# A change to a kernel

A Trainium2 kernel in Tile. Each change is traced through the code before it is run; then its result is given, and at the end why.

## The inputs

From the reference program:

~~~python
D_MODEL = 1024
BATCH = 1
SEQ = 512
DEPTH = 2
GRID_W = 64
CTX_LEN = 256
HEAD_DIM = 64
N_HEADS = D_MODEL // HEAD_DIM
HEADS_A = N_HEADS // 2
HEADS_B = N_HEADS - HEADS_A
GQA_GROUP = 4
KV_A = HEADS_A // GQA_GROUP
KV_B = HEADS_B // GQA_GROUP
WINDOW = 128
Q_BLOCK = 128
HEADS_C = D_MODEL // (2 * HEAD_DIM)
FFN_HIDDEN = ((8 * D_MODEL // 3 + 255) // 256) * 256
ROPE_THETA = 10000.0
EPS = 1e-6
NEG_INF = -1e30
N_EVEN = (DEPTH + 1) // 2
N_ODD = DEPTH // 2
EVEN_IN = (HEADS_A + 2 * KV_A + HEADS_B + 2 * KV_B) * HEAD_DIM
EVEN_OUT = (HEADS_A + HEADS_B) * HEAD_DIM
ODD_IN = 3 * 2 * HEADS_C * HEAD_DIM
ODD_OUT = HEADS_C * 2 * HEAD_DIM
kernel_name = "hybrid_dit_window_axial_diff_prefix"
_drawn_inputs = setup_inputs
def setup_inputs(seed: int = 0) -> dict:
    key = jax.random.key(seed)
    ks = jax.random.split(key, 26)
    f32 = jnp.float32
    def nrm(k, shape, s):
        return jax.random.normal(k, shape, f32) * s
    def gain(k, shape):
        return 1.0 + 0.02 * jax.random.normal(k, shape, f32)
    D, F, d = D_MODEL, FFN_HIDDEN, HEAD_DIM
    return {
        "x": nrm(ks[0], (BATCH, SEQ, D), 1.0),
        "c": nrm(ks[1], (BATCH, D), 1.0),
        "ctx": nrm(ks[2], (BATCH, CTX_LEN, D), 1.0),
        "c_ctx": nrm(ks[3], (D,), 1.0),
        "mod_w": nrm(ks[4], (DEPTH, D, 6 * D), 0.5 * D ** -0.5),
        "mod_b": nrm(ks[5], (DEPTH, 6 * D), 0.02),
        "norm_mix_w": gain(ks[6], (DEPTH, D)),
        "norm_ffn_w": gain(ks[7], (DEPTH, D)),
        "ev_w_in": nrm(ks[8], (N_EVEN, D, EVEN_IN), D ** -0.5),
        "ev_w_out": nrm(ks[9], (N_EVEN, EVEN_OUT, D), EVEN_OUT ** -0.5),
        "ev_qn_a": gain(ks[10], (N_EVEN, d)),
        "ev_kn_a": gain(ks[11], (N_EVEN, d)),
        "ev_qn_b": gain(ks[12], (N_EVEN, d)),
        "ev_kn_b": gain(ks[13], (N_EVEN, d)),
        "ev_sink_a": nrm(ks[14], (N_EVEN, HEADS_A), 0.5),
        "od_w_in": nrm(ks[15], (N_ODD, D, ODD_IN), D ** -0.5),
        "od_w_out": nrm(ks[16], (N_ODD, ODD_OUT, D), ODD_OUT ** -0.5),
        "od_qn": gain(ks[17], (N_ODD, d)),
        "od_kn": gain(ks[18], (N_ODD, d)),
        "od_lq1": nrm(ks[19], (N_ODD, d), 0.1),
        "od_lk1": nrm(ks[20], (N_ODD, d), 0.1),
        "od_lq2": nrm(ks[21], (N_ODD, d), 0.1),
        "od_lk2": nrm(ks[22], (N_ODD, d), 0.1),
        "od_subln": gain(ks[23], (N_ODD, 2 * d)),
        "ffn_w_in": nrm(ks[24], (DEPTH, D, 2 * F), D ** -0.5),
        "ffn_w_out": nrm(ks[25], (DEPTH, F, D), F ** -0.5),
    }
def setup_inputs(seed=0):
    import zlib
    import numpy as np
    out = dict(_drawn_inputs(seed))
    spreads = {}
    factors = {'norm_mix_w': 8.0,
     'norm_ffn_w': 6.625,
     'ev_qn_a': 8.0,
     'ev_kn_a': 8.0,
     'ev_qn_b': 8.0,
     'ev_kn_b': 8.0,
     'ev_sink_a': 8.0,
     'od_qn': 8.0,
     'od_kn': 8.0,
     'od_lq1': 8.0,
     'od_lk1': 8.0,
     'od_lq2': 37.516,
     'od_lk2': 8.0,
     'od_subln': 197.35}
    for name, (base, spread) in spreads.items():
        noise = np.random.default_rng([zlib.crc32(name.encode()), seed]).standard_normal(out[name].shape)
        drawn = base * np.exp(spread * noise) if base else spread * noise
        out[name] = __import__('jax').numpy.asarray(drawn.astype(out[name].dtype))
    for name, factor in factors.items():
        out[name] = (out[name] * factor).astype(out[name].dtype)
    return out
~~~

## The kernel

This version passes the check below. Parts that the changes do not touch are left out, as marked.

~~~python
import math
from contextlib import ExitStack
import numpy as np
import concourse.bass as bass
import concourse.tile as tile
from concourse import mybir
from concourse._compat import with_exitstack
F32 = mybir.dt.float32
F32R = mybir.dt.float32r
BF16 = mybir.dt.bfloat16
AF = mybir.ActivationFunctionType
ALU = mybir.AluOpType
AX = mybir.AxisListType
AP = bass.AP
P = 128
D = 1024
KT = D // P
SEQ = 512
CTX = 256
NT = (SEQ + CTX) // P
NTX = SEQ // P
TOK = SEQ + CTX
HD = 64
FFN = 2816
NF = FFN // P
# ... lines 26 to 29 left out
CTX_FIRST = (4, 5, 0, 1, 2, 3)
# ... lines 31 to 40 left out
    return AP(ap.tensor, ap.offset + step, dims[:-1] + [[2 * step, n // 2], [-step, 2]])
def bc(ap, pos, n):
    dims = [list(d) for d in ap.ap]
    return AP(ap.tensor, ap.offset, dims[:pos] + [[0, n]] + dims[pos:])
def dram_rows(ap, n=P):
    return AP(ap.tensor, ap.offset, [[0, n]] + [list(d) for d in ap.ap])
@with_exitstack
def backbone(es: ExitStack, tc: tile.TileContext, x, c, ctx, c_ctx, mod_w, mod_b, norm_mix_w, norm_ffn_w,
             ev_w_in, ev_w_out, ev_qn_a, ev_kn_a, ev_qn_b, ev_kn_b, ev_sink_a,
             od_w_in, od_w_out, od_qn, od_kn, od_lq1, od_lk1, od_lq2, od_lk2, od_subln,
             ffn_w_in, ffn_w_out, consts, masks, rope, out):
    nc = tc.nc
    PSUM = bass.MemoryType.PSUM
# ... lines 54 to 62 stand in the diff
        marks[ins.ins.engine] = ins.ins
        return ins
    def behind_marks():
        stack = ExitStack()
        for ins in marks.values():
            stack.enter_context(tc.issue_after(ins))
        return stack
    def phase_pool(name, side="left"):
        return tc.tile_pool(name=name, bufs=1, side=side, reuse_waits="tile")
    class Pool:
        def __init__(self, name, side="left"):
            self.cm = phase_pool(name, side)
            self.pool = self.cm.__enter__()
        def close(self):
            self.cm.__exit__(None, None, None)
    def raw_tile(shape, name):
        return keep.tile(shape, F32, name=name, tag="raw", bufs=2)
    def acc_tile(name, n=512, one=None):
        if one is None:
            one = turn["acc"] = 1 - turn["acc"]
        return p_1.tile([P, 512], F32, name=name, tag=f"acc{one}")[:, :n]
    def tr_tile(name, shape, dt=F32, one=None):
        if one is None:
            one = turn["tr"] = 1 - turn["tr"]
        return p_1.tile(shape, dt, name=name, tag=f"tr{one}")
    def f32(ap):
        return ap.bitcast(F32)
# ... lines 90 to 92 left out
    rows = start.pool.tile([48, P], F32, name="rows")
    nc.scalar.dma_start(rows[0:8, :], c.rearrange("o (k p) -> (o k) p", p=P))
    nc.scalar.dma_start(rows[8:16, :], c_ctx.rearrange("(k p) -> k p", p=P))
    nc.scalar.dma_start(rows[16:32, :], norm_mix_w.rearrange("l (k p) -> (l k) p", p=P))
    nc.scalar.dma_start(rows[32:48, :], norm_ffn_w.rearrange("l (k p) -> (l k) p", p=P))
# ... lines 98 to 101 left out
    nc.scalar.copy(identr, ident)
    identb = cp.tile([P, P], BF16, name="identb")
    nc.scalar.copy(identb, ident)
# ... lines 105 to 107 left out
    nc.scalar.copy(maskb, mk)
    neghalf = cp.tile([P, 8], F32, name="neghalf")
    nc.gpsimd.memset(neghalf, -0.5)
    nc.scalar.activation(rows[0:16, :], rows[0:16, :], AF.Silu)
    pcol = tr_tile("pcol", [P, 48])
    nc.tensor.transpose(pcol, rows, ident[0:48, 0:48])
    cols = cp.tile([P, 48], F32, name="cols")
    nc.vector.tensor_copy(cols, pcol)
    pb = tr_tile("pb", [P, 96])
    nc.tensor.transpose(pb, brows, ident[0:96, 0:96])
    bcol = cp.tile([P, 2, 6, KT], F32, name="bcol")
    nc.vector.tensor_copy(bcol.rearrange("p l j k -> p (l j k)"), pb)
    s_pad = cp.tile([P, KT, 32], F32, name="s_pad")
    nc.gpsimd.memset(s_pad, 0.0)
    nc.vector.tensor_copy(s_pad[:, :, 0:2], cols[:, 0:16].rearrange("p (i k) -> p k i", i=2))
# ... lines 123 to 128 left out
    modc = [cp.tile([P, 6, KT, 2], F32, name=f"modc{l}") for l in range(2)]
    aff = [cp.tile([P, 2, KT, 2], F32, name=f"aff{l}") for l in range(2)]
    def mod_chunk(l, part, n, new_tile, pool, bank, wide=None, room=("modr", 1)):
        width, pieces = 256, 2
        c0 = part * D + n * width
        ps = p_1.tile([P, width], F32, name="mod", tag=bank) if wide is None else \
            wide.tile([P, 1024], F32, name="mod", tag="sc")[:, :width]
        kp = KT // pieces
        ws = []
        for pc in range(pieces):
# ... lines 139 to 141 left out
            ws.append(w)
        for i, k in enumerate([*range(kp, KT), *range(kp)]):
            j = i % 4
            nc.tensor.matmul(ps[32 * j:32 * j + 32, :], s_pad[:, k, :], ws[k // kp][:, k % kp, :],
                             start=i < 4, stop=i >= 4, tile_position=(0, 32 * j))
        r = pool.tile([P, width], F32, name="modr", tag=room[0], bufs=room[1])
        nc.scalar.copy(r, ps)
# ... lines 149 to 156 left out
    def mod_chunks_by_pool(chunks, pool):
        width = 256
        all_accs = []
        for l, part, n, streams in chunks:
            c0 = part * D + n * width
            accs = [pool.tile([P, width], F32, name="ma", tag="ma", bufs=4) for _ in range(streams)]
            for pc in range(2):
# ... lines 164 to 166 left out
                for i, acc in reversed(list(enumerate(accs))):
                    pr = pool.tile([P, 4, width], F32, name="modp", tag="mp", bufs=1) if i else w
                    for k in range(4):
                        kk = 8 * i + 4 * pc + k
                        nc.scalar.activation(pr[:, k], w[:, k], AF.Copy, scale=cols[:, kk:kk + 1])
# ... lines 172 to 177 left out
            all_accs.extend(accs)
        ps = tr_tile("modrow", [P, width])
        for j, acc in enumerate(all_accs):
# ... lines 181 to 184 left out
        nc.scalar.copy(r[:32 * m], ps[:32 * m])
        ps = tr_tile("modcol", [P, 2, m])
# ... lines 187 to 193 left out
    def add_mod(l, part, k0, k1, ps, streams):
        mc = modc[l][:, part, k0:k1, 0:streams]
        nc.vector.tensor_tensor(mc, ps, bc(bcol[:, l, part, k0:k1], 2, streams), ALU.add)
        if part in (1, 4):
            f = 0 if part == 1 else 1
            w0 = 16 + 16 * f + 8 * l
            nc.vector.scalar_tensor_tensor(aff[l][:, f, k0:k1, 0:streams], mc, 1.0,
                                           bc(cols[:, w0 + k0:w0 + k1], 2, streams), ALU.add, ALU.mult)
    def gate_row(l, part, i, pool, bank=None):
        ps = tr_tile("gps", [KT, P])
        nc.tensor.transpose(ps, modc[l][:, part, :, i], ident)
        row = small.tile([KT, P], F32, name="grow", tag="grow", bufs=2)
        nc.vector.tensor_copy(row, ps)
        mem = dram.tile([KT, P], F32, name="gmem", tag="gmem", bufs=2)
        nc.sync.dma_start(mem, row)
        g = pool.tile([P, D], F32, name=f"g{i}", tag=f"g{i}")
        nc.sync.dma_start(g, dram_rows(mem.rearrange("k p -> (k p)")))
        return g
# ... lines 212 to 222 left out
    def norm_steps(t, xt, l, f, pool, tags=(("nh", 2), ("nhc", 2)), room=None):
# ... lines 224 to 232 left out
        hi, lo = tile_T(0, t), tile_T(1, t)
# ... lines 234 to 248 left out
        for _ in norm_steps(*args, **kw):
# ... lines 250 to 256 left out
    def unit(pool, views, shape, bufs, name, sub=None, new_tile=raw_tile):
        raw = new_tile(shape, name + "r")
        for dst, src in views(raw):
            nc.sync.dma_start(dst, src)
        if callable(pool):
            hi, lo = pool(shape)
        else:
            p_hi, p_lo = pool if isinstance(pool, tuple) else (pool, pool)
            hi = p_hi.tile(shape, F32R, name=name + "h", tag="whi", bufs=bufs)
            lo = p_lo.tile(shape, F32R, name=name + "l", tag="wlo", bufs=bufs)
# ... lines 267 to 356 left out
    def residual(xt, ps, g, n, pool=None, eng=nc.vector, rb=2):
# ... lines 358 to 360 left out
    def split(pool, src, shape, tag, bufs):
        hi = pool.tile(shape, F32R, name=tag + "h", tag=tag + "h", bufs=bufs)
        lo = pool.tile(shape, F32R, name=tag + "l", tag=tag + "l", bufs=bufs)
# ... lines 364 to 366 left out
    def weights0(b, wp, sub, new_tile=raw_tile):
        qc, kc, vc = ((b * 256, 512 + 64 * b, 640 + 64 * b) if b < 2 else
                      (768 + (b - 2) * 256, 1280 + 64 * (b - 2), 1408 + 64 * (b - 2)))
        ws = []
# ... lines 371 to 417 left out
    def attend0(b, t, state, o_t, sink, negsink, mp):
# ... lines 419 to 438 left out
        for hp in range(2):
# ... lines 440 to 442 left out
            for hh in range(2):
                sc = p_sc.tile([P, 1024], F32, name="sc", tag="sc")
# ... lines 445 to 463 left out
                es_ = small.tile([P, 2], F32, name="es", tag="es")
# ... lines 465 to 511 left out
    def in_proj1(h, tabs, wp, st, wh, qp):
        wc, tb = tabs
        ws = []
# ... lines 515 to 566 left out
    def attend1(h, t, state, o_t, nlam, subln, mp):
# ... lines 568 to 571 left out
        for a in range(2):
            sc = p_sc.tile([P, 1024], F32, name="sc", tag="sc")
# ... lines 574 to 614 left out
    class OutProj:
        def __init__(self, l, units, o_t, xs):
            self.l, self.units, self.ws, self.o_t, self.xs, self.g = l, units, [], o_t, xs, {}
# ... lines 618 to 620 left out
        def weights(self, n=KT, behind=True):
            with behind_marks() if behind else ExitStack():
                self.ws.extend(w for _, w in zip(range(n), self.units))
        def operand(self, t, k0=0, k1=KT):
            ohi, olo = tile_T(0, t), tile_T(1, t)
            if self.l == 0:
                self.xs[t] = load_x(t)
                nc.scalar.copy(ohi, self.o_t[t])
                nc.gpsimd.tensor_sub(olo, self.o_t[t], f32(ohi))
                return
            while k0 < k1:
# ... lines 632 to 636 left out
                nc.scalar.copy(ohi[:, ks], pt)
                nc.vector.tensor_sub(olo[:, ks], pt, f32(ohi[:, ks]))
                k0 += m
            if k1 == KT:
                self.xs[t] = load_x(t, True)
        def some(self, ps, t, n, ks, first, last):
            ohi, olo = tile_T(0, t), tile_T(1, t)
            for k in ks:
                a, b = (z[:, n * 512:(n + 1) * 512] for z in self.ws[k])
                nc.tensor.matmul(ps, ohi[:, k, :], a, start=k == first, stop=False)
                nc.tensor.matmul(ps, ohi[:, k, :], b, start=False, stop=False)
                self.at = nc.tensor.matmul(ps, olo[:, k, :], a, start=False, stop=k == last)
        def begin(self, t, n, bank, ks=range(KT)):
            ps = acc_tile("ops", one=bank)
            self.some(ps, t, n, ks, ks[0], None)
            return ps
        def end(self, ps, t, n, ks, pool=None, add=nc.vector):
            self.some(ps, t, n, ks, None, ks[-1])
            residual(self.xs[t], ps, self.g[0 if t < NTX else 1], n, pool, add, 1)
        def sum(self, t, n, bank=None, pool=None, add=nc.vector, ks=range(KT)):
            ps = acc_tile("ops", one=bank)
            self.some(ps, t, n, ks, ks[0], ks[-1])
            residual(self.xs[t], ps, self.g[0 if t < NTX else 1], n, pool, add, 1)
        def sums(self, t, bank=None, pool=None, add=nc.vector, order=(range(KT), range(KT))):
            for n in range(2):
                self.sum(t, n, bank, pool, add, order[n])
        def last_sums(self, t):
            ohi, olo = tile_T(0, t), tile_T(1, t)
            ps = p_sc.tile([P, 1024], F32, name="ops", tag="sc")
            for k in range(KT):
                for x, j, q in ((ohi, 0, 0), (ohi, 1, 1), (olo, 0, 2)):
                    for n in range(2):
                        c = slice(n * 512, (n + 1) * 512)
                        nc.tensor.matmul(ps[:, c], x[:, k, :], self.ws[k][j][:, c],
                                         start=k == 0 and q == 0, stop=k == KT - 1 and q == 2)
            for n in range(2):
                residual(self.xs[t], ps[:, n * 512:(n + 1) * 512], self.g[0 if t < NTX else 1], n)
    def ffn(l, xs, ntok, wp, fp, done, mods=()):
        n_tok = ntok * P
        segs = [(0, SEQ)] + ([(SEQ, TOK)] if ntok > NTX else [])
        first_segs = segs if ntok > NTX else [(0, SEQ // 2), (SEQ // 2, SEQ)]
        g = None
        wo, hid = [], []
        for p in range(NF // 2):
            def w_in(c0, name):
                res = []
                for u in range(2):
                    def views(raw, u=u):
                        yield raw, ffn_w_in[l, u * 512:(u + 1) * 512, c0:c0 + 256].rearrange(
                            "(j p) n -> p j n", p=P)
                    res.append(unit(wp[0].pool, views, [P, 4, 256], 4, name))
                return res
            wg, wu = w_in(p * 256, "wg"), w_in(FFN + p * 256, "wu")
            for j in range(2):
                def views(raw, j=j):
                    yield raw, ffn_w_out[l, (2 * p + j) * P:(2 * p + j + 1) * P, :]
                wo.append(unit(wp[1].pool, views, [P, D], 4, "wd"))
            def half(j, w, ps, sgs):
                for sg in sgs:
                    for k in range(KT):
                        whi, wlo = (z[:, k % 4, j * P:(j + 1) * P] for z in w[k // 4])
                        for a, b, q in ((whi, 0, 0), (whi, 1, 1), (wlo, 0, 2)):
                            for s0, s1 in sg:
                                nc.tensor.matmul(ps[:, s0:s1], a, cols_T(b, s0, s1)[:, k, :],
                                                 start=k == 0 and q == 0, stop=k == KT - 1 and q == 2)
            def places():
                if ntok > NTX:
                    return [p_sc.tile([P, 1024], F32, name=name, tag="sc")[:, :n_tok] for name in ("pg", "pu")]
                both = p_sc.tile([P, 1024], F32, name="pgu", tag="sc")
                return both[:, :SEQ], both[:, SEQ:]
            ps = []
            if p == 0 and ntok == NTX:
                ps = [places() for j in range(2)]
                for s in first_segs:
                    for j in range(2):
                        for w, z in zip((wg, wu), ps[j]):
                            half(j, w, z, [[s]])
            for j in range(2):
                if not (p == 0 and ntok == NTX):
                    ps.append(places())
                    if p == 0 and j == 0:
                        for s in first_segs:
                            for w, z in zip((wg, wu), ps[j]):
                                half(j, w, z, [[s]])
                    else:
                        for w, z in zip((wg, wu), ps[j]):
                            half(j, w, z, [segs])
                pg, pu = ps[j]
                sg = fp.tile([P, n_tok], F32, name="sg", tag="sg", bufs=1)
                nc.scalar.activation(sg, pg, AF.Silu)
                nc.vector.tensor_mul(pu, sg, pu)
                hid.append(split(fp, pu, [P, n_tok], "hd", 4))
            for i, mod in enumerate(mods[0] if p == 0 and mods else ()):
                mod_chunk(*mod, lambda shape, name: fp.tile(shape, F32, name=name, tag="mw", bufs=2), fp, f"tr{i % 2}", room=("ma", 4))
            if p and mods and mods[p]:
                mod_chunks_by_pool(mods[p], fp)
            if g is None:
                g = [gate_row(l, 5, i, fp) for i in range(2 if ntok > NTX else 1)]
            if p == NF // 2 - 2:
# ... lines 736 to 738 left out
            for t in CTX_FIRST[:ntok] if ntok > NTX else range(ntok):
                for n in range(2):
                    if whole and t == CTX_FIRST[0]:
                        ps = tr_tile("dps", [P, 512])
                    elif whole:
# ... lines 744 to 750 left out
                        nc.tensor.matmul(ps, hh, a, start=j == 0, stop=False)
                        nc.tensor.matmul(ps, hh, b, start=False, stop=False)
                        nc.tensor.matmul(ps, hl, a, start=False, stop=j == nj - 1)
                    residual(xs[t], ps, g[0 if t < NTX else 1], n)
                    if p == NF // 2 - 1:
                        done(t, n)
            wo, hid = [], []
    class Pinned:
        def __init__(self, eng):
            self.eng = eng
        def __getattr__(self, name):
            op = getattr(self.eng, name)
# ... lines 763 to 769 stand in the diff
        pe, dve, act, pool = (Pinned(e) for e in (nc.tensor, nc.vector, nc.scalar, nc.gpsimd))
        sub, add = ALU.subtract, ALU.add
        first_hid = [fp.tile([P, SEQ], F32R, name=f"hd{z}", tag=f"hd{z}", bufs=4) for z in "hl"]
        def load(f):
            raws = []
            for up in range(2):
                raw = fp.tile([P, KT, P], F32, name="wr", tag="wr", bufs=4)
                c0 = up * FFN + f * P
                nc.sync.dma_start(raw, wf[:, c0:c0 + P].rearrange("(j p) n -> p j n", p=P))
                raws.append((raw[:, :half], raw[:, half:]))
            return raws
        def block():
            return [new_blocks(z) for z in "hl"]
        def halves(raw, a=nc.scalar, v=nc.vector):
            hi, lo = block()
            a.copy(hi, raw)
            v.tensor_sub(lo, raw, f32(hi))
            return hi, lo
        def product(out, a, b, start=True, stop=True, eng=pe):
            for k in range(half):
                for x, y, q in ((a[0], b[0], 0), (a[0], b[1], 1), (a[1], b[0], 2)):
                    eng.matmul(out, x[:, k, :], y[:, k, :], start=start and k == 0 and q == 0,
                               stop=stop and k == half - 1 and q == 2)
        b11, b12, b21, b22 = ([hT[z][0][:, k * half:(k + 1) * half, c * cols:(c + 1) * cols] for z in range(2)]
# ... lines 794 to 806 stand in the diff
            yield
            v.tensor_sub(lo, pu, f32(hi))
            hid.append((hi, lo))
        def first_pair():
            ws, ps = [], []
            for f in range(2):
                ws.append([[halves(r) for r in raw] for raw in load(f)])
                ps.append(places())
            for c, bs in enumerate(((b11, b21), (b12, b22))):
# ... lines 816 to 822 stand in the diff
            nc.sync.dma_start(raw, ffn_w_out[l, f * P:(f + 1) * P, :])
            yield
            hi, lo = new_down("h"), new_down("l")
            act.copy(hi, raw)
            wd.append((hi, lo))
            for c in range(2):
                yield
                s = slice(c * 512, (c + 1) * 512)
                dve.tensor_sub(lo[:, s], raw[:, s], f32(hi[:, s]))
        def group(t, n, keep):
            turn["sum"] = (turn["sum"] + 1) % 4
            ps = p_1.tile([P, 512], F32, name="dps", tag=("acc0", "tr0", "acc1", "tr1")[turn["sum"]])
            for j in range(2):
                down_part(ps, hid[j], wd[j], t, n, j == 0, j == 1)
            acc = xs[t][:, n * 512:(n + 1) * 512]
            if keep:
                act.copy(acc, ps)
            yield
            if not keep:
                dve.tensor_add(acc, acc, ps)
# ... lines 843 to 848 left out
        def end(gen):
            for _ in gen:
                pass
        class Context:
            def terms(self):
                self.t1, self.t2, self.t3 = (room() for room in rooms)
                f1, f2 = (raw_tile([P, half, cols], f"tf{i}") for i in range(2))
                f3, f4 = (fp.tile([P, half, cols], F32, name=f"tf{i}", tag="wr", bufs=4) for i in (2, 3))
                for eng, t, terms in ((pool, f3, ((b22[0], b12[0], sub), (None, b22[1], add), (None, b12[1], sub))),
                                      (dve, f1, ((b12[0], b11[0], sub), (None, b12[1], add), (None, b11[1], sub))),
                                      (dve, f2, ((b22[0], f1, sub), (None, b22[1], add))),
                                      (dve, f4, ((b21[0], f2, sub), (None, b21[1], add)))):
                    for a, b, op in terms:
                        eng.tensor_tensor(t, t if a is None else f32(a), f32(b), op)
                self.raws = (f2, f1, f3)
                self.f4 = f4
            def split(self):
                for t, raw in zip((self.t2, self.t1, self.t3), self.raws):
                    act.copy(t[0], raw)
                    dve.tensor_sub(t[1], raw, f32(t[0]))
            def split_last(self):
                self.t4 = b12
# ... lines 871 to 883 stand in the diff
            def sums2(self):
                self.r2 = self.combine(self.r1, self.a11, sub)
            def sums3(self):
# ... lines 887 to 1004 stand in the diff
        ps2 = plain(w2)
        tt.terms()
# ... lines 1007 to 1067 stand in the diff
                done(t, n)
    class Pairs:
        def __init__(self):
            self.new = self.last = None
        def push(self, gen):
            self.flush()
            self.new, self.last = gen, self.new
            next(gen)
            if self.last:
                next(self.last)
        def step(self):
            next(self.new)
            self.flush()
        def flush(self):
            for _ in self.last or ():
                pass
            self.last = None
        def end(self):
            self.flush()
            for _ in self.new:
                pass
    class Staggered:
        def __init__(self):
            self.last = ()
        def push(self, gen):
            next(gen)
            self.flush()
            self.last = gen
        def flush(self):
            for _ in self.last:
                pass
            self.last = ()
    def start_tile(shape, name):
        return start.pool.tile(shape, F32, name=name, tag="mw", bufs=6)
    def start_mod(n):
        for part in range(2):
            mod_chunk(0, part, n, raw_tile if n == 3 and part == 0 else start_tile, start.pool, f"acc{part}", p_sc)
    wp = Pool("mw0", "right")
    xs = {t: load_x(t) for t in CTX_FIRST[:2]}
    start_mod(0)
    start_mod(1)
    xs.update({t: load_x(t) for t in CTX_FIRST[2:]})
    xT = start.pool.tile([P, KT, TOK], F32, name="xT")
    for t in CTX_FIRST:
        h = start.pool.tile([P, D], F32, name="nh", tag="nh", bufs=2)
        ss = small.tile([P, 1], F32, name="nss", tag="nss")
        nc.scalar.activation(h, xs[t], AF.Square, accum_out=ss)
        nc.vector.tensor_scalar(h, xs[t], rsqrt(ss, 1, 1.0 / D, "n"), None, ALU.mult)
        for g in range(2):
# ... lines 1117 to 1119 left out
            nc.scalar.copy(xT[:, 4 * g:4 * g + 4, t * P:(t + 1) * P], pt)
    start_mod(2)
    start_mod(3)
    for k in range(KT):
        for i, (s0, s1) in ((1, (SEQ, TOK)), (0, (0, SEQ))):
            nc.vector.tensor_scalar(xT[:, k, s0:s1], xT[:, k, s0:s1], aff[0][:, 0, k, i:i + 1],
                                    modc[0][:, 0, k, i:i + 1], ALU.mult, ALU.add)
        for s0, s1, ks in ((SEQ, TOK, slice(k - 1, k + 1)), (0, SEQ, slice(k, k + 1))):
            if s0 == 0 or k % 2:
                hi, lo = (cols_T(j, s0, s1)[:, ks, :] for j in range(2))
                nc.scalar.copy(hi, xT[:, ks, s0:s1])
                (nc.gpsimd if s0 else nc.vector).tensor_sub(lo, xT[:, ks, s0:s1], f32(hi))
    mods = [(0, part, n) for part in (2, 3, 4) for n in range(4)]
    ws = weights0(0, wp.pool, None, start_tile)
# ... lines 1134 to 1137 left out
    at = Pool("mix0")
# ... lines 1139 to 1144 left out
    proj = in_proj0(0, ws, tabs, wq.pool, even.pool, wq.pool)
    state = next(proj)
    for _ in proj:
        pass
    o_t = [keep.tile([P, KT, P], F32, name=f"o{t}", tag="xo", bufs=6) for t in range(NT)]
    att = Pairs()
    for b in range(4):
        order = CTX_FIRST if b < 3 else tuple(range(NT))
        att.push(attend0(b, order[0], state, o_t, sink, negsink, at.pool))
        proj = None
        if b < 3:
            if b == 1:
                tables0(1, tabs, wp.pool)
            ws = weights0(b + 1, wp.pool, nc.gpsimd.tensor_sub)
            proj = in_proj0(b + 1, ws, tabs, wq.pool, (even if b % 2 else odd).pool, (wq if b % 2 else odd).pool)
            nxt = next(proj)
        if b == 3:
# ... lines 1162 to 1165 left out
            ws = [Pool("w0u", "right"), Pool("w0d", "right")]
            opa = Pool("opa")
            xs = [None] * NT
            oproj = OutProj(0, out_units([z.pool for z in ws], ev_w_out), o_t, xs)
            oproj.gates(2, opa.pool, 0)
        for t in order:
            for hp in range(2):
                if hp == 1:
                    att.step()
                elif t != order[0]:
# ... lines 1176 to 1180 left out
                if b == 3 and hp == 0 and t == 2:
                    room = [z[:, 0] for z in ctx_room([P, 1, KT, P], F32, "nroom")]
# ... lines 1183 to 1187 left out
                if b == 3 and 2 <= t <= 4:
                    if hp == 0:
                        norm = norm_steps(t - 2, xs[t - 2], 0, 1, None, room=room)
                        next(norm)
                    else:
                        for _ in norm:
                            pass
            if proj:
                with tc.high_priority(60):
                    next(proj)
            for _ in range(MODS0[b] if t % 2 or not proj else 0):
                if mods:
                    mod_chunk(*mods.pop(0), raw_tile, at.pool, "acc0")
        state = nxt
    att.end()
# ... lines 1203 to 1209 left out
    for t in range(3, NT):
        norm_hT(t, xs[t], 0, 1, op.pool)
    op.close()
    fp = Pool("ffn0")
    def done0(t, n):
        if n == 0:
            return
        if t < NTX:
            nc.sync.dma_start(out[0, t * P:(t + 1) * P, :], xs[t])
        norm_hT(t, xs[t], 1, 0, fp.pool, (("mw", 2), ("mp", 1)))
    rest = [(1, part, n, 2 if part < 2 else 1) for part in range(6) for n in range(4)]
    mods = [[(0, 5, n) for n in range(4)]]
    for n in MODS1:
        mods.append(rest[:n])
        rest = rest[n:]
    ffn(0, xs, NT, ws, fp.pool, done0, mods)
    ws[1].close()
    ws[0].close()
# ... lines 1228 to 1234 left out
    fp.close()
    woe = Pool("woe")
    at = Pool("mix1")
# ... lines 1238 to 1243 left out
    def stream():
        for h in range(8):
            proj = in_proj1(h, tabs, wp.pool, states[(7 - h) % 3].pool, wh, at.pool)
            state[h] = next(proj)
            yield from proj
    tiles = stream()
    emitted = 0
    def emit(n):
        nonlocal emitted
        while emitted < min(n, 8 * NT):
            next(tiles)
            emitted += 1
    emit(NT)
    xs = [None] * NTX
    early = []
    def in_ctx_room(shape):
        if not early:
            early.extend(ctx_room([P, 2, D], F32R, "woc"))
        both = early.pop(0)
# ... lines 1263 to 1266 left out
    def units1():
        subs = (by_pieces, by_pieces, by_pieces, by_pieces, None, nc.gpsimd.tensor_sub, None, nc.gpsimd.tensor_sub)
        for k in range(KT):
            def views(raw, k=k):
                yield raw, od_w_out[0, k * P:(k + 1) * P, :]
            yield unit(out_pool(k), views, [P, D], 2 if k < 2 else 4, "wo", subs[k])
    oproj = OutProj(1, units1(), o_t, xs)
    def norm1(t):
        norm_hT(t, xs[t], 1, 1, opa.pool, tags=(("nh", 2), ("nhc", 2)))
    for h in range(8):
        for t in range(NTX):
# ... lines 1278 to 1280 left out
            if h == 6 and t == 3:
                oproj.operand(0, 0, 7)
                ps = oproj.begin(0, 0, 0, range(4))
                with tc.issue_after(oproj.at.ins):
                    next(tiles)
            if h == 7 and t == 0:
# ... lines 1287 to 1292 left out
                w1.append(Pool("w1u", "right"))
# ... lines 1294 to 1296 left out
                with tc.high_priority(-1000):
                    oproj.some(ps, 0, 0, range(4, 7), None, None)
            if h == 7 and t == 1:
                oproj.operand(0, 7, KT)
                oproj.operand(1, 0, 7)
                with tc.high_priority(-1000):
                    oproj.end(ps, 0, 0, [7], opa.pool, nc.gpsimd)
            if h == 7 and t == 2:
                oproj.operand(1, 7, KT)
# ... lines 1306 to 1310 left out
    oproj.operand(2, 7, KT)
    oproj.operand(3)
    norm1(0)
    oproj.sums(1, 0, opa.pool, nc.gpsimd)
    norm1(1)
    oproj.sums(2, 0, opa.pool, nc.gpsimd)
    norm1(2)
    oproj.sums(3, None, None, nc.vector, (range(KT), [4, 5, 6, 7, 0, 1, 2, 3]))
    norm1(3)
    opa.close()
    states[0].close()
    at.close()
    woe.close()
    w1.pop().close()
# ... lines 1325 to 1330 stand in the diff
                rooms.extend(ctx_room([P, 2, KT // 2, SEQ // 2], F32R, "tc"))
# ... lines 1332 to 1342 stand in the diff
def _constants():
    k = np.zeros((P, C_N), np.float32)
    p = np.arange(P)
    k[:, C_ID:C_ID + P] = np.eye(P)
    k[:, C_S2] = p % 32 == 0
    k[:, C_S2 + 1] = p % 32 == 1
    k[:, C_ONE:C_ONE + P] = 1.0
    k[:, C_S4:] = p[:, None] == 32 * np.arange(4)
    t = np.arange(SEQ)
    nf = HD // 4
    inv = np.float32(THETA) ** (-np.arange(nf, dtype=np.float32) / np.float32(nf))
    ang = np.concatenate([(t // GRID_W).astype(np.float32)[:, None] * inv,
                          (t % GRID_W).astype(np.float32)[:, None] * inv], axis=-1).astype(np.float32)
    cos, sin = np.cos(ang), np.sin(ang)
    r = np.empty((SEQ, 2, HD), np.float32)
# ... lines 1358 to 1369 left out
_OUTS = [((1, SEQ, D), "float32")]
def kernel(**inputs):
# ... lines 1372 to 1378 left out
    for name in _INS:
        a = np.ascontiguousarray(inputs[name])
        arrays[f"in_{name}_dram"] = a
        args.append(nc.dram_tensor(f"in_{name}_dram", a.shape, _mybir.dt.from_np(a.dtype), kind="ExternalInput").ap())
    for i, (shape, dtype) in enumerate(_OUTS):
        dt = _mybir.dt.from_np(np.dtype(dtype))
        args.append(nc.dram_tensor(f"out_{i}_dram", shape, dt, kind="ExternalOutput").ap())
# ... lines 1386 to 1390 left out
~~~

## The check

Each version is built for the chip and then run in the instruction-level simulator with its race detector on. The run must end, and the outputs must be finite and agree with the reference within bounds. A version can fail by a data race, a semaphore race, a deadlock, NaN or inf, wrong values, a read of memory that it has not written, or a refusal by the build. The simulator fills memory that was never written with NaN and refuses most reads of bytes that still belong to an earlier tile. Tile gives a tile its slot at its first write; tiles of one tag take their slots in the order in which the code first writes them, while other ready work may be reordered; a deadlock over slots is found when the kernel is built.

## Change 1, to the kernel above

~~~diff
--- before.py
+++ after.py
@@ -54,9 +54,10 @@
     cp = es.enter_context(tc.tile_pool(name="cp", bufs=1))
     keep = es.enter_context(tc.tile_pool(name="keep", bufs=1))
     small = es.enter_context(tc.tile_pool(name="small", bufs=6))
-    p_sc = es.enter_context(tc.tile_pool(name="p_sc", bufs=2, space=PSUM))
     dram = es.enter_context(tc.tile_pool(name="dram", bufs=1, space=bass.MemoryType.DRAM))
     p_1 = es.enter_context(tc.tile_pool(name="p_1", bufs=1, space=PSUM))
+    sc_pool = tc.tile_pool(name="p_sc", bufs=2, space=PSUM, reuse_waits="tile")
+    p_sc = sc_pool.__enter__()
     turn = {"acc": 0, "tr": 0, "sum": 0}
     marks = {}
     def mark(ins):
@@ -763,7 +764,7 @@
             def issue(*args, **kw):
                 return tc.keep_in_program_order(op(*args, **kw))
             return issue
-    def ffn_by_blocks(l, xs, new_blocks, new_down, fp, rooms, done):
+    def ffn_by_blocks(l, xs, p_fb, new_blocks, new_down, fp, rooms, done):
         half = KT // 2
         cols = SEQ // 2
         wf = ffn_w_in[l]
@@ -794,13 +795,12 @@
                               for k in range(2) for c in range(2))
         rows = [[hT[z][0][:, k * half:(k + 1) * half, :SEQ] for z in range(2)] for k in range(2)]
         def places():
-            ps = p_sc.tile([P, 1024], F32, name="pgu", tag="sc")
-            return ps, ps.rearrange("p (r c) -> p r c", c=cols)
+            return [p_fb.tile([P, SEQ], F32, name=n, tag=n) for n in ("pu", "pg")]
         def hidden(ps, a=nc.scalar, v=nc.vector, tiles=None):
             sg = fp.tile([P, SEQ], F32, name="sg", tag="sg", bufs=1)
-            a.activation(sg, ps[:, SEQ:], AF.Silu)
+            a.activation(sg, ps[1], AF.Silu)
             yield
-            pu = ps[:, :SEQ]
+            pu = ps[0]
             hi, lo = tiles or [fp.tile([P, SEQ], F32R, name=f"hd{z}", tag=f"hd{z}", bufs=4) for z in "hl"]
             v.tensor_mul(pu, sg, pu)
             a.copy(hi, pu)
@@ -816,7 +816,8 @@
                 for f in range(2):
                     for up in range(2):
                         for k in range(2):
-                            product(ps[f][1][:, (0 if up else 2) + c], ws[f][up][k], bs[k], k == 0, k == 1, nc.tensor)
+                            product(ps[f][0 if up else 1][:, c * cols:(c + 1) * cols], ws[f][up][k], bs[k],
+                                    k == 0, k == 1, nc.tensor)
             return ps
         def down(f):
             raw = raw_tile([P, D], "wdr")
@@ -871,13 +872,15 @@
                 act.copy(b12[0], self.f4)
                 dve.tensor_sub(b12[1], self.f4, f32(b12[0]))
         tt = Context()
+        todo, made = [], []
         class Weights:
             def __init__(self, f):
                 (self.a11, self.a12), (self.a21, self.a22) = load(f)
-                self.w = []
+                self.w = [None] * 7
             def combine(self, a, b, op):
                 r = fp.tile([P, half, P], F32, name="ws", tag="ws", bufs=4)
-                pool.tensor_tensor(r, a, b, op)
+                for k in range(0, half, 2):
+                    pool.tensor_tensor(r[:, k:k + 2], a[:, k:k + 2], b[:, k:k + 2], op)
                 return r
             def sums1(self):
                 self.r1 = self.combine(self.a21, self.a22, add)
@@ -887,118 +890,156 @@
                 self.r3 = self.combine(self.a11, self.a21, sub)
             def sums4(self):
                 self.r4 = self.combine(self.a12, self.r2, sub)
-            def hi(self):
-                name, eng = (("a11", dve), ("r2", pool), ("r1", pool), ("r3", dve), ("a12", dve),
-                             ("a22", dve), ("r4", dve))[len(self.w)]
-                raw = getattr(self, name)
-                hi, lo = block()
-                act.copy(hi, raw)
-                self.w.append((hi, lo, raw, eng))
-            def lo(self, i):
-                hi, lo, raw, eng = self.w[i]
-                eng.tensor_sub(lo, raw, f32(hi))
-        def by_blocks(w, nxt, after, dn, groups, last):
-            ps, z = places()
-            e, b, a, c = (z[:, i] for i in range(4))
-            q, u, v, ww = (fp.tile([P, cols], F32, name=n, tag=n, bufs=1) for n in "quvw")
-            gen = iter(groups)
-            open_group = []
-            def sum_group():
-                g = next(gen, None)
-                if g is not None:
-                    next(g)
-                    open_group.append(g)
-            def add_group():
-                if open_group:
-                    end(open_group.pop())
-            def hi():
-                if nxt:
-                    nxt.hi()
-            def lo(i):
-                if nxt:
-                    nxt.lo(i)
-            product(a, w.w[0], b11)
-            if nxt:
-                nxt.sums3()
+        def hi():
+            if todo:
+                w, i = todo.pop(0)
+                raw = getattr(w, ("a11", "r2", "r1", "r3", "a12", "a22", "r4")[i])
+                w.w[i] = block()
+                act.copy(w.w[i][0], raw)
+                made.append((w.w[i], raw, i in (1, 2)))
+        def lo():
+            if made:
+                (h, t), raw, by_pool = made.pop(0)
+                if by_pool:
+                    for k in range(0, half, 2):
+                        pool.tensor_sub(t[:, k:k + 2], raw[:, k:k + 2], f32(h)[:, k:k + 2])
+                else:
+                    dve.tensor_sub(t, raw, f32(h))
+        class Tile:
+            def __init__(self, w, four=None):
+                self.w = w.w
+                self.ps = places()
+                (self.e, self.b), (self.a, self.c) = ((p[:, :cols], p[:, cols:]) for p in self.ps)
+                self.q, self.u, self.v, self.s = four or [fp.tile([P, cols], F32, name=n, tag=n, bufs=1) for n in "quvw"]
+            def product(self, i):
+                out = (self.a, self.b, self.c, self.e, self.a, self.e, self.c)[i]
+                product(out, self.w[i], (b11, tt.t2, tt.t1, tt.t3, b21, tt.t4, b22)[i])
+            def after(self, i):
+                e, b, a, c = self.e, self.b, self.a, self.c
+                if i == 0:
+                    act.copy(self.q, a)
+                elif i == 1:
+                    dve.tensor_add(self.u, b, self.q)
+                elif i == 2:
+                    dve.tensor_add(self.v, c, self.u)
+                elif i == 3:
+                    dve.tensor_add(b, e, self.v)
+                    dve.tensor_add(self.s, e, self.u)
+                elif i == 4:
+                    dve.tensor_add(a, a, self.q)
+                elif i == 5:
+                    dve.tensor_add(e, e, self.s)
+                else:
+                    dve.tensor_add(c, c, self.v)
+                    self.rest = hidden(self.ps, act, dve)
+                    next(self.rest)
+        def by_blocks(w, nxt, after, dn, groups, last, early):
+            t = Tile(w)
+            t.product(0)
+            nxt.sums3()
             hi()
             if last:
-                next(last)
-            yield
-            product(b, w.w[1], tt.t2)
-            act.copy(q, a)
+                next(last.rest)
+            t.product(1)
+            t.after(0)
             if last:
-                end(last)
-            lo(0)
+                end(last.rest)
+            lo()
             hi()
-            lo(1)
-            yield
-            product(c, w.w[2], tt.t1)
-            dve.tensor_add(u, b, q)
+            lo()
+            next(groups[0])
+            t.after(1)
             hi()
-            lo(2)
-            yield
-            sum_group()
-            dve.tensor_add(v, c, u)
+            lo()
+            t.product(2)
+            end(groups[0])
             hi()
-            lo(3)
             next(dn)
-            yield
-            product(e, w.w[3], tt.t3)
-            add_group()
+            t.product(3)
+            t.after(2)
+            lo()
+            nxt.sums4()
+            next(groups[1])
+            t.after(3)
             next(dn)
-            if nxt:
-                nxt.sums4()
-            yield
-            sum_group()
-            dve.tensor_add(b, e, v)
-            dve.tensor_add(ww, e, u)
             hi()
-            yield
-            product(a, w.w[4], b21)
-            add_group()
+            t.product(4)
+            end(groups[1])
             end(dn)
-            if after:
-                after.sums1()
-            yield
-            sum_group()
-            dve.tensor_add(a, a, q)
-            lo(4)
+            after.sums1()
+            if early:
+                after.sums2()
+            next(groups[2])
+            t.after(4)
+            lo()
             hi()
-            yield
-            product(e, w.w[5], tt.t4)
-            add_group()
-            lo(5)
-            if after:
+            t.product(5)
+            end(groups[2])
+            lo()
+            if not early:
                 after.sums2()
-            yield
-            product(c, w.w[6], b22)
-            dve.tensor_add(e, e, ww)
+            t.product(6)
+            t.after(5)
             hi()
-            lo(6)
-            yield
-            sum_group()
-            dve.tensor_add(c, c, v)
-            rest = hidden(ps, act, dve)
-            next(rest)
-            yield
-            add_group()
-            yield rest
+            lo()
+            next(groups[3])
+            t.after(6)
+            end(groups[3])
+            return t
+        def last_two(wa, wb, dns, last):
+            a, b = Tile(wa), None
+            order = ((0, 0), (0, 1), (1, 0), (0, 2), (0, 3), (1, 1), (0, 4), (1, 2), (0, 5), (0, 6),
+                     (1, 3), (1, 4), (1, 5), (1, 6))
+            for n, (second, i) in enumerate(order):
+                if second and not b:
+                    four = fp.tile([P, 4, cols], F32, name="quvw", tag="wr", bufs=4)
+                    b = Tile(wb, [four[:, k] for k in range(4)])
+                (b if second else a).product(i)
+                if n == 0:
+                    next(last.rest)
+                    wb.sums3()
+                else:
+                    second, i = order[n - 1]
+                    (b if second else a).after(i)
+                if n == 1:
+                    end(last.rest)
+                lo()
+                hi()
+                if n == 4:
+                    wb.sums4()
+                if n in (3, 5):
+                    next(dns[0])
+                if n == 7:
+                    end(dns[0])
+                if n in (6, 8):
+                    next(dns[1])
+                if n == 9:
+                    end(dns[1])
+                if n == 11:
+                    next(a.rest)
+                if n == 12:
+                    end(a.rest)
+                if n in (4, 10):
+                    resumed(n // 6)
+            b.after(6)
+            next(b.rest)
+            end(b.rest)
         hid, wd = [], []
         first = first_pair()
         w2 = [[halves(r, act, dve) for r in raw] for raw in load(2)]
-        end(hidden(first[0][0], act, dve, first_hid))
+        end(hidden(first[0], act, dve, first_hid))
         for t in range(NTX):
             nc.sync.dma_start(out[0, t * P:(t + 1) * P, :], xs[t])
         downs = [down(0), down(1)]
         for d in downs:
             next(d)
         w3 = [[halves(r, act, dve) for r in raw] for raw in load(3)]
-        end(hidden(first[1][0], act, dve))
+        end(hidden(first[1], act, dve))
         def plain(ws):
-            ps, _ = places()
+            ps = places()
             for up in range(2):
                 for k in range(2):
-                    product(ps[:, (0 if up else SEQ):][:, :SEQ], ws[up][k], rows[k], k == 0, k == 1)
+                    product(ps[0 if up else 1], ws[up][k], rows[k], k == 0, k == 1)
             return ps
         for d in downs:
             end(d)
@@ -1007,61 +1048,74 @@
         pending = [(t, n) for t in range(NTX) for n in range(2)]
         for t, n in pending[:4]:
             end(group(t, n, True))
-        nxt = Weights(4)
-        after = Weights(5)
+        w4 = Weights(4)
+        w5 = Weights(5)
+        todo.extend((w4, i) for i in range(7))
         end(hidden(ps2, act, dve))
         tt.split()
         ps3 = plain(w3)
-        nxt.sums1()
-        nxt.sums2()
-        nxt.sums3()
+        w4.sums1()
+        w4.sums2()
+        w4.sums3()
         for i in range(5):
-            nxt.hi()
-            nxt.lo(i)
-        nxt.sums4()
+            hi()
+            lo()
+        w4.sums4()
         downs = [down(2), down(3)]
         for d in downs:
             end(d)
-        for t, n in pending[4:]:
-            end(group(t, n, True))
+        rest = hidden(ps3, act, dve)
+        next(rest)
+        end(group(*pending[4], True))
         tt.split_last()
-        end(hidden(ps3, act, dve))
-        for i in range(5, 7):
-            nxt.hi()
-            nxt.lo(i)
-        after.sums1()
-        after.sums2()
+        end(group(*pending[5], True))
+        next(rest)
+        hi()
+        lo()
+        end(group(*pending[6], True))
+        end(rest)
+        hi()
+        lo()
+        end(group(*pending[7], True))
+        w5.sums1()
+        w5.sums2()
         del hid[:2], wd[:2]
         last = None
-        g = None
         def resumed(t):
             xr = raw_tile([P, D], "xr")
             nc.sync.dma_start(xr, out[0, t * P:(t + 1) * P, :])
             dve.tensor_mul(xs[t], xs[t], g)
             dve.tensor_add(xs[t], xs[t], xr)
-        for f in range(4, NF):
-            w, nxt = nxt, after
-            after = Weights(f + 2) if f + 2 < NF else None
+        w, nxt = w4, w5
+        for f in range(4, NF - 2):
+            after = Weights(f + 2)
+            if f < NF - 3:
+                todo.extend((nxt, i) for i in range(7))
+            else:
+                todo.extend(((nxt, 0), (nxt, 1), (after, 0), (nxt, 2), (nxt, 3), (after, 1), (nxt, 4), (after, 2),
+                             (nxt, 5), (nxt, 6), (after, 3), (after, 4), (after, 5), (after, 6)))
             d = down(f)
             next(d)
-            some = [] if f >= NF - 2 else [group(*tn, False) for tn in pending[f % 2 * 4:f % 2 * 4 + 4]]
-            if f == NF - 4:
-                g = gate_row(l, 5, 0, fp)
-            for i, rest in enumerate(by_blocks(w, nxt, after, d, some, last)):
-                if f >= NF - 2 and i in (4, 8):
-                    resumed((f - NF + 2) * 2 + (i == 8))
-            last = rest
-            if f % 2 and f < NF - 1:
+            some = [group(*tn, False) for tn in pending[f % 2 * 4:f % 2 * 4 + 4]]
+            last = by_blocks(w, nxt, after, d, some, last, f == NF - 3)
+            w, nxt = nxt, after
+            if f % 2:
                 del hid[:2], wd[:2]
-        end(last)
+        g = gate_row(l, 5, 0, fp)
+        dns = [down(NF - 2), down(NF - 1)]
+        for d in dns:
+            next(d)
+        last_two(w, nxt, dns, last)
+        resumed(2)
+        resumed(3)
         for half_ in range(2):
-            todo = pending[half_ * 4:half_ * 4 + 4]
+            four = pending[half_ * 4:half_ * 4 + 4]
             open_ = [p_1.tile([P, 512], F32, name="dps", tag=("acc0", "tr0", "acc1", "tr1")[i]) for i in range(4)]
             if half_ == 0:
-                for ps, (t, n) in zip(open_, todo):
+                for ps, (t, n) in zip(open_, four):
                     for j in range(3):
                         down_part(ps, hid[j], wd[j], t, n, j == 0, False)
-            for ps, (t, n) in zip(open_, todo):
+            for ps, (t, n) in zip(open_, four):
                 for j in range(3 * (half_ == 0), 4):
                     down_part(ps, hid[j], wd[j], t, n, j == 0, j == 3)
                 residual(xs[t], ps, g, n)
@@ -1325,6 +1379,8 @@
     blocks = Pool("w1b", "right")
     downs = Pool("w1d", "right")
     fp = Pool("ffn1")
+    sc_pool.__exit__(None, None, None)
+    fb_pool = tc.tile_pool(name="p_fb", bufs=2, space=PSUM, reuse_waits="tile")
     def new_room(j):
         if j < 2:
             if not rooms:
@@ -1332,11 +1388,12 @@
             return rooms[j][:, 0], rooms[j][:, 1]
         return [keep.tile([P, KT // 2, SEQ // 2], F32R, name=f"t3{z}", tag="xo", bufs=6) for z in "hl"]
     rooms = []
-    ffn_by_blocks(1, xs, lambda z: blocks.pool.tile([P, KT // 2, P], F32R, name="wb" + z, tag="wb" + z, bufs=9),
+    ffn_by_blocks(1, xs, fb_pool.__enter__(), lambda z: blocks.pool.tile([P, KT // 2, P], F32R, name="wb" + z, tag="wb" + z, bufs=9),
                   lambda z: downs.pool.tile([P, D], F32R, name="wd" + z, tag="wd" + z, bufs=4), fp.pool,
                   [lambda j=j: new_room(j) for j in range(3)],
                   lambda t, n: nc.sync.dma_start(out[0, t * P:(t + 1) * P, n * 512:(n + 1) * 512],
                                                  xs[t][:, n * 512:(n + 1) * 512]))
+    fb_pool.__exit__(None, None, None)
     fp.close()
     downs.close()
     blocks.close()
~~~

### Trace

1. Hunks in the diff's order:
 - `p_sc` moves after `p_1` and is held by `sc_pool` (PSUM, 2 x [P,1024]).
 - `ffn_by_blocks` takes `p_fb`.
 - `places()` gives two one-bank tiles, tags `pu` and `pg`; `hidden` and `first_pair` index them.
 - `Weights.w` becomes 7 slots, and `combine` goes in k-pairs on the pool engine.
 - `hi()`/`lo()` become queues `todo` and `made` over tags `wbh`/`wbl` (9 slots).
 - `Tile`, a straight-line `by_blocks`, and `last_two`, which interleaves f=20 and f=21.
 - The driver: `plain`, the ordering of `group`, and the loop to `NF - 2`; then `g`, two `down`s, `last_two`, `resumed`.
 - `sc_pool` exits and `fb_pool` opens before the blocks.

2. PSUM space. `p_1` has `acc0`, `acc1`, `tr0`, `tr1`, one 2 KiB bank each: 4 banks. `p_fb` has 2 tags x 2 bufs x [P,512] F32: 4 banks. The total is 8 of 8, the same as with `p_sc` (2 x 2 banks). `p_sc` is opened last, so its exit before `fb_pool` opens follows stack order, and its two tags never coexist with `p_fb`. Space is fine.

3. Does the quadrant layout still agree? Before, `e, b, a, c` were z columns 0 to 3, with e,b in the `pu` half and a,c in the gate half. Now `self.e, self.b` come from `ps[0]` (`pu`) and `self.a, self.c` from `ps[1]` (`pg`). `first_pair` picks `0 if up else 1`, and `hidden` activates `ps[1]`. These agree.

4. Accumulation. Product 4 writes `a` again with start. It clears the bits of the whole `pg` bank, as the Trainium skill's page on PSUM says of `first_mm`, but leaves data in place. `c` holds a finished product 2 by then, and nothing later adds to it in PSUM by matmul without a fresh start. Each product's own twelve matmuls run back to back on the pinned `pe`, so no group is open across another's start.

5. Do the sums read each quadrant before it is rewritten? In `by_blocks`, `after(0)` copies `a` before product 4. `after(2)` reads `c` before product 6. `after(3)` reads `e` and writes `b` and `s` before product 5 rewrites `e`. In `last_two`, `after` trails its product by one trip: for tile a, products 0..6 are at n=0,1,3,4,6,8,9 and their sums at n=1,2,4,5,7,9,10. Product 4 (n=6) follows sum 0 (n=1), and product 5 (n=8) follows sum 3 (n=5). Tile b has products at n=2,5,7,10,11,12,13, and its sum 3 at n=11 precedes product 5 at n=12. Values hold.

6. Block ring, 9 slots. `by_blocks` calls `hi()` seven times. At f=19 it pops a0,a1,b0,a2,a3,b1,a4 of the mixed list; `last_two` then pops b2 at n=0, a5 at n=1, a6 at n=2, b3 at n=3, b4 at n=4, b5 at n=5, b6 at n=6. a6 is the tenth of this list and reuses a0's slot (product at n=0); b3 reuses a1's (n=1), b4 b0's (n=2), b5 a2's (n=3), b6 a3's (n=4). Every release is emitted earlier, and product b2 at n=7 has its block from n=0. The ring is sound.

7. Tile b's `quvw` is [P,4,256] F32, 4 KiB, the same as a `wr` tile [P,8,128] F32. Size is fine.

8. Generators. `hidden` needs three advances: one in `after(6)`, one `next`, one `end`. In `last_two` tile a gets these at n=10, 11, 12, and tile b after the loop. `down` needs four: DMA; copy and `wd.append`; first `tensor_sub`; second. `dns[0]` gets the first before the call, then n=3, 5, 7; `dns[1]` then n=6, 8, 9. `hid` and `wd` are appended in order f=20, f=21.

9. Can the raw slots carry this? `raw_tile` is `keep.tile(shape, F32, name=name, tag="raw", bufs=2)`. `dns = [down(NF - 2), down(NF - 1)]` followed by `next(d)` for each writes two `wdr` tiles by DMA: both slots are taken. The readers of the first are `act.copy(hi, raw)` at n=3 and `dve.tensor_sub(lo[:, s], raw[:, s], ...)` at n=5 and n=7.

10. At n=4, `if n in (4, 10): resumed(n // 6)` runs `resumed(0)`. It takes `xr = raw_tile([P, D], "xr")`, a third tile of tag `raw`, first written by `nc.sync.dma_start(xr, ...)`. That write needs the slot of the first `wdr`, the oldest, which is released only after the `tensor_sub` emitted at n=7. The other slot, of `dns[1]`, is read until n=9, so it is no way out.

11. Could the scheduler move the later subtractions ahead? `resumed` ends with `dve.tensor_add(xs[t], xs[t], xr)`, and `down` uses `dve.tensor_sub`. Both go through the same `Pinned(nc.vector)`, whose `issue` returns `tc.keep_in_program_order(op(*args, **kw))`. So on the Vector engine the add of n=4 precedes the subtractions of n=5 and n=7. The add waits for the `xr` DMA, the DMA for the slot, and the slot for the subtractions, which stand behind the add. That is a cycle.

12. How did the removed code avoid it? It had one `down(f)` live per tile, with `resumed` at yields 4 and 8. At yield 4 one slot held `wdr` and the other was free for `xr`. By yield 8 `end(dn)` had been emitted, so the oldest slot was released ahead in DVE order. Opening both `down`s first removed that free slot.

13. `resumed(1)` at n=10 would come after both `end(dns[..])` (n=7, n=9) and is harmless by itself; only n=4 falls inside the interval.

14. Weighing. Layout, PSUM banks, accumulation, the block ring and the generator counts close. The `raw` ring does not: two live `wdr` tiles, a third `xr`, and a pinned DVE order form a wait cycle on any schedule. The forecast is a deadlock over slots, found at the build, before any value or race could be judged.

Verdict before the run: it deadlocks (chance of passing: 4 in 100).

### Result

The version deadlocked.

~~~text
DeadlockException: Deadlock detected!
Tile xr_18555 (needed by I-18556, InstDMACopy from kernel.py::1086) is waiting for a slot of tag 'raw' of pool 'keep' (bufs=2); all of that tag's slots are held by wdr_18444, wdr_18446.
If the tiles on a line above must be live at the same time, raise bufs= for their tag or give some of them another tag.
  line 1443, in kernel: with _tile.TileContext(nc, schedule_with_timeline_sim=True) as tc:
~~~

## Trying a fix

Steps 9 to 12 found this: `xr_18555` is the third `raw` tile, written by `resumed(0)` at n=4, and `wdr_18444` and `wdr_18446` are the two opened downs holding both slots of `keep`. A repair must put `resumed(0)` after `end(dns[0])`; a third slot would only cost SBUF.

~~~diff
--- before.py
+++ after.py
@@ -1020,6 +1020,6 @@
                 if n == 12:
                     end(a.rest)
-                if n in (4, 10):
-                    resumed(n // 6)
+                if n in (8, 10):
+                    resumed(n // 10)
             b.after(6)
             next(b.rest)
~~~

At n=8 the last subtraction from the first `wdr` is already emitted, so `xr` has a slot whose release stands ahead of it on the pinned Vector engine. At n=10 `end(dns[1])` has been emitted as well, and 8 // 10 and 10 // 10 give tokens 0 and 1. No tile or byte is added. The rings `ws`, `wr`, `hd` and `wb` close on a recount of `last_two`; a fault elsewhere that the build stop hid is the remaining risk. Chance of passing: 87 in 100.

The patched version passed the check.

The run confirms that taking `xr` at n=8 breaks the slot cycle and that values and races of this version hold in the simulator; the patched version was not run on a chip. The patch cures the fault, giving up the early `xr` load at n=4. "must put" is too strong: a third `raw` slot, if SBUF has room for it, or opening `dns[1]` after `resumed(0)`, would break the cycle too. The "tokens 0 and 1" are the values of `t`, each a tile of 128 tokens.

## Why change 1 failed

A tile that finds its tag full needs at least one holder whose release does not wait for that tile's own consumer, whether through data or through an engine kept in order. The rule follows from the stated slot rule and the two `raw` slots with pinned Vector order in the code. Before the change the loop over `f` had one `down` open at a time, so a slot was free at the first `resumed`.

On a chip. The build stops while the instructions are being ordered, so no program exists and nothing reaches a chip.

The trace in hindsight. Steps 9 to 11 decided it.

Step 2 is false in "its two tags never coexist with `p_fb`": the printed `p_sc` tiles all carry the one tag `sc`, with two buffers. The bank total is unaffected.

Step 11 reads the effect of `tc.keep_in_program_order` from its name; the result bears it out. The counts of steps 5, 6 and 8 recount the same from the printed `order`, `todo` list and generators. The failing version never ran, so its result settled neither values nor races. The patched version shares the bank layout, the block ring and the order of products and sums, and it passed, which leaves those closures standing.

To carry over. When a change makes more tiles of a tag live at once, so that all its slots are held, look for any further tile of that tag taken before the holders' last readers are emitted, and check whether every holder's release waits for its consumer, as it does when the consumer stands ahead of those readers on an engine kept in program order.
